# A change to a kernel

A Trainium2 kernel in raw Bass. Each change is traced through the code before it is run; then its result is given, and at the end why.

## The inputs

From the reference program:

~~~python
D_MODEL = 1024
BATCH = 1
SEQ = 512
DEPTH = 1
CHUNK = 64
LEFT_CHUNKS = 8
BAND = (LEFT_CHUNKS + 1) * CHUNK
N_HEADS = 8
HEAD_DIM = 64
D_ATTN = N_HEADS * HEAD_DIM
D_CONV = 512
CONV_K = 31
MAX_REL = 128
D_FF = 2816
FFN_CONV_K = 3
EPS = 1e-6
NEG_INF = -1e30
IN_WIDTHS = (D_ATTN, D_ATTN, D_ATTN, D_CONV, D_CONV, D_MODEL, D_MODEL)
D_IN = D_ATTN * 3 + D_CONV * 2 + D_MODEL * 2
DEPTH_2 = 2
N_MIXERS = 2
PLE_DIM = 256
NEG_BIG = -1e30
A_HEADS = 16
A_KV_HEADS = 4
A_GROUP = A_HEADS // A_KV_HEADS
A_HEAD_DIM = D_MODEL // A_HEADS
A_WIDTH = A_HEADS * A_HEAD_DIM
A_KV_WIDTH = A_KV_HEADS * A_HEAD_DIM
A_IN = A_WIDTH + 2 * A_KV_WIDTH + A_WIDTH
WINDOW = 128
BLOCK = 128
B_HEADS = 16
B_NOPE = 64
B_ROPE = 32
B_VDIM = 64
B_WIDTH = B_HEADS * B_VDIM
Q_LORA = 384
KV_LORA = 256
B_IN = Q_LORA + KV_LORA + B_ROPE + B_WIDTH
ROPE_THETA = 10000.0
Q_BLOCK = 128
N_A = (DEPTH_2 + 1) // 2
N_B = DEPTH_2 // 2
_drawn_inputs = setup_inputs
def setup_inputs(seed=0):
    out = dict(first_inputs(seed))
    for name, value in second_inputs(seed + 1).items():
        if name != "x":
            out[name + "_2"] = value
    return out
def setup_inputs(seed=0):
    import zlib
    import numpy as np
    out = dict(_drawn_inputs(seed))
    spreads = {}
    factors = {'b_ada': 3.992,
     'b_in': 8.0,
     'b_dw_conv': 8.0,
     'b_conv_ln': 8.0,
     'b_conv_o': 8.0,
     'b_dw_ffn': 8.0,
     'norm_g_2': 4.574,
     'a_sink_2': 64.0,
     'b_q_norm_2': 8.0,
     'b_kv_norm_2': 8.0,
     'ple_norm_g_2': 13.875}
    for name, (base, spread) in spreads.items():
        noise = np.random.default_rng([zlib.crc32(name.encode()), seed]).standard_normal(out[name].shape)
        drawn = base * np.exp(spread * noise) if base else spread * noise
        out[name] = __import__('jax').numpy.asarray(drawn.astype(out[name].dtype))
    for name, factor in factors.items():
        out[name] = (out[name] * factor).astype(out[name].dtype)
    return out
~~~

## The kernel

This version passes the check below. Parts that the changes do not touch are left out, as marked.

~~~python
from contextlib import ExitStack
import numpy as np
import concourse.bass as bass
from concourse import mybir
F32 = mybir.dt.float32
F32R = mybir.dt.float32r
ALU = mybir.AluOpType
ACT = mybir.ActivationFunctionType
AX = mybir.AxisListType
P = 128
TOK = 512
D = 1024
KT = D // P
NT = TOK // P
EPS = 1e-6
H1 = 8
# ... lines 17 to 27 left out
A_HEADS, A_KV, A_GROUP = 16, 4, 4
# ... lines 29 to 36 left out
CHW = KT * P
RAW = 2
SLOTS = 4
WEIGHT_LEAD = 3
LIN = 4
# ... lines 42 to 48 left out
CH = {}
N_CHUNKS = 0
for _name, _n in STAGES:
    CH[_name] = N_CHUNKS
# ... lines 53 to 70 left out
def head_order():
    order = []
    for pair in range(A_KV // 2):
        for j in range(A_GROUP):
            order += [2 * pair * A_GROUP + j, (2 * pair + 1) * A_GROUP + j]
    return order
LN_SUM, LN_SUB, LN_SQUARE, LN_SCALE, LN_OUT = 17, 18, 20, 25, 28
ADA_FIRST = 2
TAP_LAG = 10
def tap_sequence():
    order = []
    for k in range(CONV_K + TAP_LAG):
        order += [(f, k) for f in range(2) if k < CONV_K] + ([(2, k - TAP_LAG)] if k >= TAP_LAG else [])
# ... lines 84 to 98 stand in the diff
            order.append(("var", 0))
# ... lines 100 to 107 stand in the diff
        h, t = divmod(i, NT)
# ... lines 109 to 115 stand in the diff
    if h % 2 == 0 and t >= 1:
        pieces.append(("q", h + 2, t - 1, t))
    if h % 2 == 1 and t <= 1:
        pieces.append(("k", h + 1, t, t + 1))
    if h % 2 == 1 and t >= 2:
        pieces.append(("q", h + 2, t - 2, t - 1))
    if h % 2 == 0 and t == 0:
        pieces.append(("q", h + 1, QT - 1, QT))
    pieces = [p for p in pieces if p[1] < B_HEADS and not (h == 0 and t == 0)]
    if t >= 1 and 1 <= h <= B_HEADS:
        pieces.append(("o", h - 1, t - 1, t))
    if t == 0 and h >= 2:
        pieces.append(("o", h - 2, 3, 4))
# ... lines 129 to 131 left out
def mla_tiles():
    order = [("k", 0), ("q", 0)] + [("v", t) for t in range(2 * NT)] + [("q", 1)]
    for i in range(NT * B_HEADS + NT + 1):
        for kind, h, _, end in mla_pieces(*divmod(i, NT)):
# ... lines 136 to 138 left out
def build(nc, t_x, t_w, t_ada, t_vecs, t_ident, t_rope, t_rope_k, t_rel, t_alibi, t_sink, t_p, out, pl_store):
    with ExitStack() as ctx:
# ... lines 141 to 147 left out
        a_hi = nc.alloc_sbuf_tensor_at("a_hi", [P, KT, TOK], F32R, offset=a_at)
        a_lo = nc.alloc_sbuf_tensor_at("a_lo", [P, KT, TOK], F32R, offset=a_at + 4 * KT * TOK)
        z3 = nc.alloc_sbuf_tensor_at("z3", [P, KT, TOK], F32, offset=a_at + 4 * KT * TOK)
        w_raw = sb("w_raw", [P, RAW, CHW])
        w_hi, w_lo = sb("w_hi", [P, SLOTS, CHW], F32R), sb("w_lo", [P, SLOTS, CHW], F32R)
# ... lines 153 to 161 left out
        sq = sb("sq", [P, 2, TOK])
# ... lines 163 to 185 left out
        acc_g = at("acc_g", 104, [P, D])
# ... lines 187 to 211 left out
        z2 = at("z2", 48, [P, KT, TOK])
# ... lines 213 to 234 left out
        ps = ctx.enter_context(nc.psum_tensor("ps", [P, 8, TOK], F32))
# ... lines 236 to 251 left out
        lin_done = sem("lin_done")
# ... lines 253 to 261 left out
        R = h_ready
# ... lines 263 to 266 left out
        def plan(n, s, start=0, per=1):
            first = len(evicted)
            evicted.extend((s, start + per * (j + 1)) for j in range(n))
            return first
        LT = {}
# ... lines 272 to 281 left out
        for kind, j in mixer_tiles():
            tile1[kind, j] = len(evicted)
            evicted.append({"o": (R["o1_half"], j + 1), "l": (tmp_w, tmps_ahead + j + 1), "g": (R["gate_t"], j + 1), "mean": (R["ln_mean"], CT),
# ... lines 285 to 288 left out
        LT["mix"] = plan(KT, R["y_f"])
        up_free = 2
        LT["up"] = len(evicted)
        for i in range(FT):
            evicted += [(R["u_val"], up_free + i + 1), (R["u_gate"], up_free + i + 1)]
        n_up = len(evicted)
        tmps_a = tmps_ahead + H1 // 2 + 2 * KT + FT
# ... lines 296 to 303 stand in the diff
                z_at[j] = len(evicted)
            evicted.append({"z": (R["z_t"], j + 1), "o": ((R["o2_half"], o_full)[j % 2], j // 2 + 1)}[kind])
        for l, s in (("a", 0), ("b", KT)):
            if l == "b":
                LT["b_c"] = len(evicted)
                evicted += [(R["cq"], j + 1) for j in range(QT + KVT)] + [(R["kr"], 1)]
                LT["b_z"] = plan(KT, R["z_tb"])
                tile3 = {}
                for kind, h in mla_tiles():
                    tile3[kind, h] = len(evicted)
                    evicted.append({"v": (R["v_b"], h + 1), "k": (R["k_b"], h + 2), "q": (R["q_t"], h + 1), "l": (R["o3_norm"], h + 1),
                                    "o": (R["o3_half"], h // 2 + 1) if h % 2 == 0 else (o_full, A_HEADS // 2 + h // 2 + 1)}[kind])
            LT[l + "_out"] = plan(KT, R["x_attn"], s)
# ... lines 317 to 335 left out
        full = [(0, NT)] * NT
        n1 = NT * H1
        n2 = n1 + NT * A_HEADS
        attn1 = Attn(H1, 0, lambda h: (qk_hi[half(h), h // 2, :], qk_lo[half(h), h // 2, :]),
# ... lines 340 to 343 left out
        attn2 = Attn(A_HEADS, n1, lambda h: (b_hi[half(h), h // 2, :], b_lo[half(h), h // 2, :]),
# ... lines 345 to 358 left out
            used_at[CH["gates"] + f] = (lin_done, tile1["g", f] + 1)
# ... lines 360 to 399 left out
        def _(pool):
# ... lines 401 to 431 left out
            for k in range(1, CONV_K):
# ... lines 433 to 435 left out
                pool.tensor_tensor(c_acc[:, CT - 1, :], c_acc[:, CT - 1, :], sq[:, k % 2, :], ALU.add).then_inc(conv_step_p, 1)
            for u in range(2 * KT):
# ... lines 438 to 440 left out
                if k:
                    if k > 1:
                        pool.wait_ge(ada_g_used, (KT - 1) * group + k - 1)
                    pool.tensor_tensor(acc[:, :], acc[:, :], ada_g[u % 2][:, :], ALU.add).then_inc(ada_g_used, 1)
# ... lines 445 to 452 left out
            def add_square(name, k):
                if 1 <= k <= KT - 2:
# ... lines 455 to 457 left out
                    pool.tensor_tensor(sq[:, 0, :], sq[:, 0, :], sq[:, 1, :], ALU.add).then_inc(sq_used, 1)
            for u in range(16):
                if u == 0:
                    pool.wait_ge(lin_done, tile1["o", H1 - 1] + 1)
# ... lines 462 to 471 left out
            def add_gated_square(k):
                if 1 <= k <= KT - 2:
# ... lines 474 to 476 left out
                    pool.tensor_tensor(s2[:, 0, :], s2[:, 0, :], s2[:, 1, :], ALU.add).then_inc(s2_used, 1)
            def add_input_square(k):
# ... lines 479 to 481 left out
                pool.tensor_tensor(s0[:, 0, :], s0[:, 0, :], s0[:, k, :], ALU.add).then_inc(s0_used, 1)
# ... lines 483 to 496 left out
            for layer in range(2):
                if layer == 0:
# ... lines 499 to 501 left out
                    for pair in range(A_HEADS // 2):
                        if pair >= 2:
                            pool.wait_ge(m_ready, attn2.n0 + 2 * NT * (pair - 1))
# ... lines 505 to 510 left out
                else:
                    for g in range(16):
                        pool.wait_ge(R["q_t"], g + 1)
                        pool.tensor_tensor(q3_f[64:96, :], q3_f[64:96, :], q3_r[64:96, :], ALU.add).then_inc(R["q_r"], 1)
# ... lines 515 to 528 left out
                pool.wait_ge((R["o2"], R["o3"])[layer], 8)
# ... lines 530 to 535 left out
        def _(pe):
            events, squares = [0], [0]
            def mm3(o, w, r, start, stop, skip=False):
                pe.matmul(o, w[0], r[0], start=start, stop=False, skip_group_check=skip)
                pe.matmul(o, w[0], r[1], start=False, stop=False, skip_group_check=skip)
                return pe.matmul(o, w[1], r[0], start=False, stop=stop, skip_group_check=skip)
            def weights(n):
                pe.wait_ge(w_lo_done, n + 1)
                return w_hi[:, n % SLOTS, :], w_lo[:, n % SLOTS, :]
            def free_bank(tile):
                if tile >= LIN:
                    s, val = (R["y_d"], KT) if n_up <= tile < n_up + LIN else evicted[tile - LIN]
                    pe.wait_ge(s, val)
                return ps[:, tile % LIN, :]
            def cols(w, at, width=P):
                return tuple(part[:, at:at + width] for part in w)
            def tiles(name, n, src, ready=None, base=0, kt=KT, per=1, between=None, first=0):
                for f in range(first, first + n):
                    o = free_bank(LT[name] + f)
                    w = weights(CH[name] + f // per)
                    for k in range(kt):
                        if ready is not None:
                            pe.wait_ge(ready, base + k + 1)
                        m = mm3(o, cols(w, P * (f % per * kt + k)), (src[0][:, k, :], src[1][:, k, :]), k == 0, k == kt - 1)
                    m.then_inc(lin_done, 1)
                    if between is not None:
                        between(f)
# ... lines 563 to 598 left out
            def square_sum(k, n):
# ... lines 600 to 603 left out
                pe.matmul(ps[:, STAT_BANK, :], ones[:, :], sq[:, q % 2, :], start=(k == 0), stop=(k == n - 1)).then_inc(sq_used, 1)
                squares[0] += 1
            def added_squares(name):
# ... lines 607 to 610 left out
                pe.matmul(ps[:, STAT_BANK, :], ones[:, :], sq[:, 0, :], start=True, stop=False).then_inc(sq_used, 1)
                pe.wait_ge(sq_ready, q + KT)
                pe.matmul(ps[:, STAT_BANK, :], ones[:, :], sq[:, 1, :], start=False, stop=True).then_inc(sq_used, 1)
                squares[0] += KT
            def mod_group(g, acc):
                pe.wait_ge(*((ada_g_used, (KT - 1) * (g - 1)) if g in (2, 3) else (ada_used, KT * (g + 1 if g < 2 else g - 1))))
                if g:
                    pe.wait_ge(mod_ready, g)
                for j in range(KT):
                    m = pe.matmul(ps[:, MOD_BANK, j:j + 1], acc[:, P * j:P * j + P], ones[:, 0:1], start=True, stop=True)
                m.then_inc(mod_sum, 1)
            def pair_scores(a, i):
# ... lines 623 to 627 left out
                q = [cols(a.q(h + j), P * t) for j in range(2)]
                k = [cols(a.k(h + j), P * b, P * (e - b)) for j in range(2)]
                for part, (w, r) in enumerate(((0, 0), (0, 1), (1, 0))):
                    for j in range(2):
                        m = pe.matmul(ps[:, S_BANK + j, 0:P * (e - b)], q[j][w], k[j][r], start=(part == 0), stop=(part == 2))
                        if part == 2:
                            m.then_inc(s_done, 1)
            def half_values(a, i):
# ... lines 636 to 641 stand in the diff
                keys = a.over_keys[t // 2]
                for c, (s, t0, t1) in enumerate(keys):
                    r = tuple(pt[:, s, 2 * P * j + P * t0:2 * P * j + P * t1] for pt in a.pt)
                    m = mm3(o[:, P * t0:P * t1], a.v(h, s), r, c == 0, c == len(keys) - 1, skip=True)
                m.then_inc(lin_done if j else v_half, 1)
            def turn(a, i):
                n = a.n0 + i
                if a is attn3:
                    pe.wait_ge(s_free, n - n2 + 1)
                elif a is attn1:
# ... lines 652 to 666 left out
            def pair_attention(a, after, between=None):
                pe.wait_ge(stat_free, events[0])
                for i in range(a.steps + NT + 1):
                    if i < a.steps and i % 2 == 0:
                        pair_scores(a, i)
                    if between is not None:
                        between(i)
                    if 0 <= i - 5 < a.steps and a.step(i - 5)[1] % 2:
                        half_values(a, i - 5)
                    if 0 <= i - 3 < a.steps:
                        turn(a, i - 3)
                    after(i)
                    if a is attn1 and i % 8 == 3 and i >= 11:
                        inverses(a, i // 8 - 1)
            def scores3(h, t):
# ... lines 682 to 686 left out
                mm3(ps[:, S_BANK + n % 2, :], cols(attn3.q(h), P * t), attn3.k(h), True, True).then_inc(s_done, 1)
# ... lines 688 to 710 left out
            A, B = (a_hi, a_lo), (b_hi, b_lo)
            tiles("ple", KT, (p_hi, p_lo), R["p"], kt=PT_K, per=4)
# ... lines 713 to 716 left out
            tiles("ple", KT // 2, p_last, R["p"], PT_K, kt=PT_K, per=4, first=KT)
            mod_group(0, acc_a[:, 0, :])
            tiles("ple", KT // 2, p_last, R["p"], PT_K, kt=PT_K, per=4, first=KT + KT // 2)
            mod_group(1, acc_a[:, 1, :])
            together("glu", A, R["h1"], lags=(0, 0, 1, 3))
            tiles("glu", 8 - LIN, A, first=LIN)
# ... lines 723 to 729 stand in the diff
                    o = ps[:, tile1["g", f] % LIN, :]
                    if k == 0:
                        free_bank(tile1["g", f])
                    m = mm3(o, cols(weights(CH["gates"] + f), P * k), (a_hi[:, k, :], a_lo[:, k, :]), k == 0, k == KT - 1, skip=True)
                    if k == KT - 1:
                        m.then_inc(lin_done, 1)
            def conv_mean():
                o = free_bank(tile1["mean", 0])
# ... lines 738 to 742 left out
            def conv_square(k):
                o = free_bank(tile1["var", 0]) if k == 0 else ps[:, tile1["var", 0] % LIN, :]
                pe.wait_ge(sq_ready, squares[0] + 1)
                m = pe.matmul(o, ones[:, :], sq[:, squares[0] % 2, :], start=(k == 0), stop=(k == CT - 1), skip_group_check=True)
                m.then_inc(sq_used if k < CT - 1 else lin_done, 1)
                squares[0] += 1
# ... lines 749 to 755 stand in the diff
                    conv_square(i - LN_SQUARE - 1)
# ... lines 757 to 764 stand in the diff
                    o = free_bank(LT["ac"] + 2 * f + j)
                    for k in range(CT):
                        if j:
                            pe.wait_ge(R["cv"], k + 1)
                        m = mm3(o, cols(w, P * (CT * j + k)), (src[0][:, k, :], src[1][:, k, :]), k == 0, k == CT - 1)
                    m.then_inc(lin_done, 1)
                if f == 0:
                    mod_group(3, acc_p)
            mod_group(4, acc_b)
            tiles("mix", KT, (y_hi, y_lo), R["y"])
            def residual_sums():
# ... lines 776 to 780 left out
                total(STAT_BANK, sq[:, 0, :], stop=False).then_inc(sq_used, 1)
# ... lines 782 to 784 left out
                total(STAT_BANK, sq[:, 1, :], start=False).then_inc(sq_used, 1)
# ... lines 786 to 825 left out
            for f in reversed(range(KT)):
                for k in range(FT - 3, FT):
# ... lines 828 to 830 left out
                    slot = (CH["down"] + k) % SLOTS
# ... lines 832 to 835 left out
                    elif f == 0:
# ... lines 837 to 839 left out
            together("a_q", A, R["in_a"], lambda j: added_squares("norm_a") if j == 1 else None)
            tiles("a_q", KT - LIN, A, first=LIN)
            tiles("a_k", 2, A)
            pe.wait_ge(rs_ready, 6)
            begin_event()
            for t in range(NT):
# ... lines 846 to 869 stand in the diff
                    free_bank(LT[l + "_out"])
                w = weights(CH[l + "_out"])
# ... lines 872 to 877 stand in the diff
                    out_block(l, src, o_ready, k)
# ... lines 879 to 885 stand in the diff
                else:
                    square_sum(*((f - 1, QT) if f <= QT else (f - 1 - QT, KVT)))
            tiles("b_c", 6, B, R["in_b"], between=lora_norms)
            tiles("b_z", KT, B)
            pe.wait_ge(R["cqn"], QT + KVT)
            pe.wait_ge(R["kr"], 3)
            def project(tile, h, at, src, begin, end, n):
                w = weights(CH["b_h"] + h // 2)
                o = ps[:, tile % LIN, :]
                if begin == 0:
                    free_bank(tile)
                for k in range(begin, end):
                    m = mm3(o, cols(w, P * (at + k)), (src[0][:, k, :], src[1][:, k, :]), k == 0, k == n - 1, skip=True)
# ... lines 899 to 935 left out
        def _(act):
            tmps, sqs, rss, evs, prods = [0], [0], [0], [0], [0]
            def split(n):
                if n >= N_CHUNKS:
                    return
                act.wait_ge(w_land[n % RAW], 16 * (n // RAW + 1))
                if n >= SLOTS:
                    act.wait_ge(*used_at[n - SLOTS])
                act.activation(w_hi[:, n % SLOTS, :], w_raw[:, n % RAW, :], ACT.Copy, scale=chunk_scale(n)).then_inc(w_hi_done, 1)
            def hi_of_tmp(dst, n=None):
                act.wait_ge(tmp_w, tmps[0] + 1)
                act.activation(dst, tmp[:, tmps[0] % 2, :] if n is None else tmp[:, tmps[0] % 2, 0:n], ACT.Copy).then_inc(hi_done, 1)
                tmps[0] += 1
            def square(src, s, val, added=None):
# ... lines 950 to 953 left out
                slot = q % 2 if added is None else min(added, 1)
                act.activation(sq[:, slot, :], src, ACT.Square).then_inc(sq_ready, 1)
# ... lines 956 to 958 left out
            def rsqrt(n):
                if n == D_CONV:
                    act.wait_ge(lin_done, tile1["var", 0] + 1)
                    act.activation(rs[:, rss[0] % 3, :], ps[:, tile1["var", 0] % LIN, :], ACT.Ln, bias=EPS, scale=1.0 / n).then_inc(sq_used, 1)
# ... lines 963 to 1018 left out
            def pair_attention(a, outs, after):
                for i in range(a.steps + 2 * NT):
                    if 0 <= i - 3 < a.steps:
                        pair_turn_hi(a, i - 3)
                    if i < a.steps:
                        exps(a, i)
                    if a is attn2 and 0 <= i - 1 < a.steps:
                        norms(a, i - 1)
                    after(i)
                    if i % 8 == 6 and i >= 14:
                        outs(i // 8 - 1)
# ... lines 1030 to 1056 left out
            def ple_out(j):
                act.wait_ge(lin_done, LT["ple"] + j + 1)
                act.activation(pl_out[:, j, :], ps[:, (LT["ple"] + j) % LIN, :], ACT.Copy).then_inc(R["pl"], 1)
# ... lines 1060 to 1081 left out
            for k in range(KT):
                act.wait_ge(tmp_w, tmps[0] + 1)
                act.activation(a_hi[:, k, :], tmp[:, tmps[0] % 2, :], ACT.Identity, bias=mod[:, k:k + 1]).then_inc(hi_done, 1)
# ... lines 1085 to 1095 left out
            def conv_products(n):
                for k in range(prods[0], min(prods[0] + n, CONV_K)):
# ... lines 1098 to 1101 left out
                    else:
                        if k > 2:
                            act.wait_ge(conv_step_p, k - 2)
                        act.activation(sq[:, k % 2, :], src, ACT.Copy, scale=w).then_inc(conv_prod, 1)
                    prods[0] = k + 1
            for f in range(8):
# ... lines 1108 to 1112 left out
                act.activation(qk_hi[:, f, :], ps[:, (LT["qk"] + f) % LIN, :], ACT.Identity, bias=qk_bias(f)).then_inc(hi_done, 1)
# ... lines 1114 to 1118 left out
            for t in range(NT):
                act.wait_ge(lin_done, LT["v"] + t + 1)
                act.activation(v_hi[:, t, :], ps[:, (LT["v"] + t) % LIN, :], ACT.Copy).then_inc(hi_done, 1)
            conv_products(CONV_K)
            act.wait_ge(R["halves"], 5)
            def gate_tanh1(f):
                if KT <= f < KT + 6:
                    act.wait_ge(s_done, 2 * NT * ((f - KT) // 2 + 1))
                act.wait_ge(lin_done, tile1["g", f] + 1)
                act.activation(x[:, f, :] if f < KT else gate_b[f - KT][:, :], ps[:, tile1["g", f] % LIN, :], ACT.Tanh,
                               bias=halves[:, f:f + 1], scale=0.5).then_inc(R["gate_t"], 1)
            def ada_product(u):
                k = u % KT
                act.wait_ge(ada_g_land[u % 2], 16 * (u // 2 + 1))
                if u == KT:
                    act.wait_ge(conv_step, CONV_K * (CT - 1))
                    act.wait_ge(conv_step_p, CONV_K - 1)
# ... lines 1136 to 1145 stand in the diff
                    for k in range(i - LN_SQUARE, i - LN_SQUARE + 2):
                        square(c_acc[:, k, :], R["ln_mean"], k + 1)
                if i == LN_SQUARE + 4:
                    ln_exp_set()
                    rsqrt(D_CONV)
                if i in (LN_SCALE + 1, LN_SCALE + 3):
                    for k in range(i - LN_SCALE - 1, i - LN_SCALE + 1):
# ... lines 1153 to 1155 left out
                        act.activation(sq[:, k % 2, :], c_acc[:, k, :], ACT.Tanh).then_inc(R["cn_sig"], 1)
            pair_attention(attn1, out1_hi, mixer_step)
# ... lines 1158 to 1205 left out
            with act.Fori(0, FT // 2) as i:
                for pair in range(2):
                    for j in range(2):
# ... lines 1209 to 1212 left out
                        act.activation(w_hi[:, n % SLOTS, :], w_raw[:, n % RAW, :], ACT.Copy).then_inc(w_hi_done, 1)
# ... lines 1214 to 1229 left out
            with act.Fori(0, (FT - 6) // 4) as i:
                for j in range(4):
# ... lines 1232 to 1234 left out
                    act.activation(w_hi[:, n % SLOTS, :], w_raw[:, n % RAW, :], ACT.Copy).then_inc(w_hi_done, 1)
# ... lines 1236 to 1246 left out
            for k in range(KT):
                act.wait_ge(R["x_ffn"], k + 1)
                act.activation(a_hi[:, k, :], x[:, k, :], ACT.Identity, scale=v("norm_a", k)).then_inc(hi_done, 1)
# ... lines 1250 to 1254 left out
            for f in range(KT):
                if f:
                    split(CH["a_q"] + f + LIN)
# ... lines 1258 to 1263 left out
                split(CH["a_v"] + f + WEIGHT_LEAD)
            evs[0] += 1
            for t in range(NT):
                hi_of_tmp(va_hi[:, t, :], 256)
            split(CH["a_z"] + WEIGHT_LEAD)
# ... lines 1269 to 1277 stand in the diff
                    act.activation(sq[:, f % 2, :], z2[:, f, :], ACT.Tanh).then_inc(R["z_sig"], 1)
            pair_attention(attn2, pairs_of(o_pair2, b_hi, o_full), gate_tanh)
            def rest(l, after, nxt):
                i = 0 if l == "a" else 1
                ln_exp_set()
                for k in range(KT):
                    split(CH[l + "_out"] + k + WEIGHT_LEAD)
                    scaled_input(after, f"ple_g{i}", k, R["x_attn"], KT * i + k + 1, k)
                rsqrt(D)
                for k in range(KT):
                    act.wait_ge(R["gt"], KT * i + k + 1)
                    act.activation(gs2[:, k % 2, :], gs2[:, k % 2, :], ACT.Sigmoid).then_inc(R["gsig"], 1)
                    split(CH[l + "_gate"] + k + WEIGHT_LEAD)
                    if k == KT - 1:
                        ln_exp_set()
                    if nxt is not None:
                        act.wait_ge(R["x_ple"], KT * i + k + 1)
                        act.activation(nxt[:, k, :], x[:, k, :], ACT.Identity, scale=v("norm_b", k)).then_inc(hi_done, 1)
                    square(x[:, k, :], R["x_ple"], KT * i + k + 1, k)
                rsqrt(D)
# ... lines 1298 to 1314 left out
            for f in range(KT):
# ... lines 1316 to 1319 left out
                act.activation(sq[:, f % 2, :], z3[:, f, :], ACT.Tanh).then_inc(R["z_sigb"], 1)
            def key_hi(h):
# ... lines 1322 to 1327 left out
                act.activation(k3_hi[0:64, h % 2, :], ps[64 * (h % 2):64 * (h % 2) + 64, tile % LIN, :], ACT.Copy).then_inc(hi_done, 1)
# ... lines 1329 to 1346 left out
            for j in range(2 * NT):
                tile, s = tile3["v", j], slice(TOK * (j // NT), TOK * (j // NT) + TOK)
                act.wait_ge(lin_done, tile + 1)
                act.activation(vb_hi[:, j % NT, s], ps[:, tile % LIN, :], ACT.Copy).then_inc(hi_done, 1)
# ... lines 1351 to 1355 left out
        def _(dve):
            tmps, his, lin, steps, taps, units, rss, evs = [0], [0], [0], [0], [0], [0], [0], [0]
            def split(n):
                if n >= N_CHUNKS:
                    return
                dve.wait_ge(w_hi_done, n + 1)
                raw, hi = w_raw[:, n % RAW, :], w_hi[:, n % SLOTS, :].bitcast(F32)
                if chunk_scale(n) == 1.0:
                    dve.tensor_tensor(w_lo[:, n % SLOTS, :], raw, hi, ALU.subtract).then_inc(w_lo_done, 1)
                else:
                    dve.scalar_tensor_tensor(w_lo[:, n % SLOTS, :], raw, chunk_scale(n), hi, ALU.mult, ALU.subtract).then_inc(w_lo_done, 1)
# ... lines 1367 to 1386 left out
            def mod_unit():
# ... lines 1388 to 1390 left out
                slot, turn = (u % 6, u // 6) if late < 0 else (6 + late % len(ada_b), late // len(ada_b))
                src = ada_a[:, u % 6, :] if late < 0 else ada_b[late % len(ada_b)][:, :]
                acc = acc_a[:, u // 8, :] if u < 16 else acc_b[:, :]
                dve.wait_ge(ada_land[slot], 16 * (turn + 1))
# ... lines 1395 to 1399 left out
                else:
                    dve.wait_ge(ada_used, u)
                    dve.scalar_tensor_tensor(acc, src, c_act[:, k:k + 1], acc, ALU.mult, ALU.add).then_inc(ada_used, 1)
            def mod_group(g):
                grp = (1, 0, *ADA_LATE)[g]
                dve.wait_ge(mod_sum, g + 1)
                dve.tensor_tensor(mod[:, KT * grp:KT * grp + KT], ps[:, MOD_BANK, 0:KT], v("b_ada", KT * grp, KT),
                                  ALU.add).then_inc(mod_ready, 1)
            def gain(i, name, grp, add):
                dve.scalar_tensor_tensor(gvec[:, KT * i:KT * i + KT], mod[:, KT * grp:KT * grp + KT], add, v(name, 0, KT),
                                         ALU.add, ALU.mult).then_inc(gains, 1)
# ... lines 1411 to 1415 left out
            def conv_taps(n):
                for i in range(taps[0], min(taps[0] + n, len(tap_order))):
# ... lines 1418 to 1420 left out
                    if k == 0:
                        dve.wait_ge(R["glu"], f + 1)
                        dve.tensor_scalar(tap_sum(i), src, w, v("b_dw", f), ALU.mult, ALU.add).then_inc(conv_step, 1)
                    else:
                        before = tap_order.index((f, k - 1))
                        dve.wait_ge(conv_step, before + 1)
                        dve.scalar_tensor_tensor(tap_sum(i), src, w, tap_sum(before), ALU.mult, ALU.add).then_inc(conv_step, 1)
            def pair_maxima(a, i):
# ... lines 1429 to 1449 left out
                dve.tensor_tensor_reduce(dst, ps[:, S_BANK + n % 2, 0:w], bias, -1.0, least, ALU.add, ALU.min, col[:, 0, c:c + 1]).then_inc(m_ready, 1)
# ... lines 1451 to 1466 left out
            def invert_sums(a, pair):
                dve.wait_ge(*((s_free, 2 * NT * (pair + 1)) if a is attn3 else (e_done, a.n0 + 2 * NT * (pair + 1))))
# ... lines 1469 to 1489 left out
            def pair_attention(a, half_out, after, pair_lo=None):
                for i in range(a.steps + 2 * NT):
                    if i < a.steps and i % 2 == 0:
                        pair_maxima(a, i)
                    if a is attn2 and 0 <= i - 1 < a.steps:
                        inverse(a, i - 1)
                    if 0 <= i - 3 < a.steps:
                        pair_turn_lo(a, i - 3)
                    if a is attn2 and 0 <= i - 1 < a.steps:
                        norms(a, i - 1)
                    if i < a.steps and i % 2 == 0:
                        pair_maxima(a, i + 1)
                    if i % 4 == 1 and i >= 9:
                        half_out(i // 4 - 2)
                    if a is attn1 and i % 8 == 5 and i >= 13:
                        divide1(i // 8 - 1)
                    after(i)
                    if a is attn1 and i % 8 == 0 and i >= 8 and i <= a.steps:
                        invert_sums(a, i // 8 - 1)
                    if a is attn1 and i % 8 == 1 and i >= 9:
                        spread_inverses(a, i // 8 - 1)
                    if pair_lo is not None and i % 8 == 7 and i >= 15:
                        pair_lo(i // 8 - 1)
# ... lines 1513 to 1553 left out
            def modulated(r, i, grp, ready):
                for k in range(KT + 1):
# ... lines 1556 to 1560 left out
                    if k:
                        his[0] += 1
                        dve.wait_ge(hi_done, his[0])
                        dve.scalar_tensor_tensor(a_lo[:, k - 1, :], tmp[:, (tmps[0] - (2 if k < KT else 1)) % 2, :],
                                                 mod[:, KT * grp + k - 1:KT * grp + k], a_hi[:, k - 1, :].bitcast(F32),
                                                 ALU.add, ALU.subtract).then_inc(ready, 1)
# ... lines 1567 to 1597 left out
            def out1(j):
                src, q = bank(attn1.lin(j)), slice(2 * P * (j % 2), 2 * P * (j % 2) + 2 * P)
                for h in range(2):
                    m = dve.tensor_copy(tmp[half(h), tmps[0] % 2, q], src[half(h), 2 * P * h:2 * P * h + 2 * P])
                m.then_inc(R["o1_half"], 1)
            def out1_lo(pair):
                his[0] += 1
                dve.wait_ge(hi_done, his[0])
# ... lines 1606 to 1613 stand in the diff
                if i in (LN_SUB, LN_SUB + 1):
                    for k in pair:
                        dve.scalar_tensor_tensor(c_acc[:, k, :], bank(tile1["mean", 0]), -1.0 / D_CONV, c_acc[:, k, :], ALU.mult,
                                                 ALU.add).then_inc(R["ln_mean"], 1)
                if i == LN_SCALE:
                    r = wait_rs()
                    for k in range(CT):
                        dve.tensor_tensor(c_acc[:, k, :], c_acc[:, k, :], r, ALU.mult).then_inc(R["cn"], 1)
                if i == LN_SCALE + 1:
                    for k in range(CT):
                        dve.wait_ge(R["cn"], k + 1)
                        dve.tensor_scalar(c_acc[:, k, :], c_acc[:, k, :], halves[:, 2 * KT + k:2 * KT + k + 1],
                                          halves[:, 2 * KT + CT + k:2 * KT + CT + k + 1], ALU.mult, ALU.add).then_inc(R["ch"], 1)
                if i in (LN_OUT, LN_OUT + 2):
                    for k in range(i - LN_OUT, i - LN_OUT + 2):
                        dve.wait_ge(R["cn_sig"], k + 1)
                        dve.scalar_tensor_tensor(c_acc[:, k, :], sq[:, k % 2, :], 1.0, c_acc[:, k, :], ALU.add, ALU.mult).then_inc(R["cs"], 1)
            assert tmps[0] == tmps_ahead
            def divide1(pair):
                inv = bank(attn1.inv(pair))
                dve.wait_ge(R["o1_half"], 2 * pair + 2)
                slot = tmp_slot()
                dve.tensor_tensor(slot, slot, inv, ALU.mult).then_inc(tmp_w, 1)
# ... lines 1637 to 1642 left out
            for f in range(KT):
                split(CH["ac"] + f + WEIGHT_LEAD)
                dve.scalar_tensor_tensor(gprod[:, :], x[:, f, :], 1.0, bank(LT["ac"] + 2 * f), ALU.add, ALU.mult).then_inc(R["gate_a"], 1)
# ... lines 1646 to 1651 left out
                slot = tmp_slot()
                dve.wait_ge(R["gate_a"], f + 1)
                dve.scalar_tensor_tensor(slot, gprod[:, :], 0.5, c_out[f % 2][:, :], ALU.mult, ALU.add).then_inc(tmp_w, 1)
                lo_of_tmp(y_lo[:, f, :], y_hi[:, f, :], R["y"])
            mod_group(4)
            def cross_product(n):
# ... lines 1658 to 1665 left out
                dve.tensor_tensor(dst, ps[:, S3_BANK, :], s3[:, 1, :], ALU.add).then_inc(s3_ready, 1)
# ... lines 1667 to 1690 left out
            dve.tensor_tensor(x_sum[:, :], ps[:, MOD_BANK, :], x_sum[:, :], ALU.add).then_inc(x_sum_ready, 1)
# ... lines 1692 to 1698 left out
            for k in range(KT):
                if k >= 2:
                    dve.wait_ge(R["h2"], k - 1)
                slot = tmp_slot()
                dve.scalar_tensor_tensor(slot, x[:, k, :], gvec[:, 2 * KT + k:2 * KT + k + 1], r2, ALU.mult, ALU.mult).then_inc(tmp_w, 1)
# ... lines 1704 to 1707 left out
                dve.scalar_tensor_tensor(a_lo[:, k, :], slot, mod[:, 3 * KT + k:3 * KT + k + 1], a_hi[:, k, :].bitcast(F32),
                                         ALU.add, ALU.subtract).then_inc(R["h2"], 1)
# ... lines 1710 to 1715 left out
            with dve.Fori(0, FT // 2) as i:
                for pair in range(2):
# ... lines 1718 to 1722 left out
                    for tap in (1, 0):
                        for j, (c, s, u_s, w_at) in enumerate(((c_val, R["cf_val"], R["u_val"], 0), (c_gate[:, :], R["cf_gate"], R["u_gate"], FT))):
# ... lines 1725 to 1728 left out
                            dve.scalar_tensor_tensor(c, u_ff[:, 2 * pair + j, tap:tap + TOK],
                                                     vecs[:, bass.ds(i * 2 + (VO["w_dwf"] + tap * 2 * FT + w_at + pair), 1)],
                                                     c, ALU.mult, ALU.add).then_inc(s, 1)
                    dve.wait_ge(R["gel"], i * 2 + (pair + 1))
                    dve.wait_ge(R["cf_val"], i * 4 + (2 * pair + 2))
                    slot = (t0 + pair) % 2
                    dve.tensor_tensor(tmp[:, slot, :], gel, c_val, ALU.mult).then_inc(tmp_w, 1)
# ... lines 1736 to 1765 left out
            def summed_square(k):
                if 1 <= k <= KT - 2:
                    dve.wait_ge(sq_ready, SQ["norm_a"] + k + 1)
                    dve.wait_ge(sq_used, SQ["norm_a"] + k - 1)
                    dve.tensor_tensor(sq[:, 0, :], sq[:, 0, :], sq[:, 1, :], ALU.add).then_inc(sq_used, 1)
            scaled_y(y_d, 0, 3)
            for k in range(KT):
                dve.wait_ge(dve_step, steps[0])
                dve.tensor_tensor(x[:, k, :], x[:, k, :], y_d[:, k, :], ALU.add).then_inc(R["x_ffn"], 1)
# ... lines 1775 to 1780 left out
            for f in range(KT):
# ... lines 1782 to 1785 left out
                slot = tmp_slot()
                dve.scalar_tensor_tensor(slot, src, HD ** -0.5, r, ALU.mult, ALU.mult).then_inc(tmp_w, 1)
                lo_of_tmp(b_lo[:, f, :], b_hi[:, f, :], R["q_a"])
            for f in range(2):
# ... lines 1790 to 1792 left out
                slot = tmp_slot()
                dve.tensor_tensor(slot, src, r, ALU.mult).then_inc(tmp_w, 1)
# ... lines 1795 to 1800 left out
            for t in range(NT + 1):
# ... lines 1802 to 1806 left out
                if t:
                    slot = (tmps[0] - (2 if t < NT else 1)) % 2
# ... lines 1809 to 1812 left out
            def out2(j):
                pair, q = j // 2, slice(2 * P * (j % 2), 2 * P * (j % 2) + 2 * P)
                if j % 2 == 0:
                    dve.wait_ge(R["z_a"], pair + 1)
                    if pair >= 2:
                        dve.wait_ge(R["o2"], pair - 1)
                src = bank(attn2.lin(j))
                for h in range(2):
                    m = dve.tensor_tensor(o_pair2[half(h), pair % 2, q], src[half(h), 2 * P * h:2 * P * h + 2 * P],
                                          z2[half(h), pair, q], ALU.mult)
                m.then_inc(o_full if j % 2 else R["o2_half"], 1)
            def half_out3(h):
                rows, pair = half(h), h // 2
                if pair >= 2 and h % 2 == 0:
                    dve.wait_ge(R["o3"], pair - 1)
                dve.tensor_tensor(o_pair3[rows, pair % 2, :], bank(attn3.lin(h))[rows, :], z3[rows, pair, :], ALU.mult
# ... lines 1829 to 1842 stand in the diff
                if l == "b":
                    dve.wait_ge(w_lo_done, CH["b_out"] + WEIGHT_LEAD)
                for k in range(KT):
                    split(CH[l + "_out"] + k + WEIGHT_LEAD)
                    dve.tensor_tensor(x[:, k, :], bank(LT[l + "_out"] + k), x[:, k, :], ALU.add).then_inc(R["x_attn"], 1)
                    scaled_lo(after[1], after[0], f"ple_g{i}", k, R["x_attn"], KT * i + k + 1, R["in_g"])
                r = wait_rs()
                for k in range(KT):
                    g = gs2[:, k % 2, :]
                    dve.tensor_tensor(g, bank(LT[l + "_gate"] + k), r, ALU.mult).then_inc(R["gt"], 1)
                    if nxt is not None and k:
                        scaled_lo(nxt[1], nxt[0], "norm_b", k - 1, R["x_ple"], KT * i + k, R["in_b"])
                    dve.wait_ge(R["gsig"], KT * i + k + 1)
                    dve.wait_ge(pl_in, 16 * (i + 1))
                    step(dve.tensor_tensor(pl[:, k, :], pl[:, k, :], g, ALU.mult))
                    dve.tensor_tensor(x[:, k, :], x[:, k, :], pl[:, k, :], ALU.add).then_inc(R["x_ple"], 1)
                    split(CH[l + "_gate"] + k + WEIGHT_LEAD)
                if nxt is not None:
                    scaled_lo(nxt[1], nxt[0], "norm_b", KT - 1, R["x_ple"], KT * i + KT, R["in_b"])
            rest("a", (a_hi, a_lo), (b_hi, b_lo))
            r = wait_rs()
            def lora_inputs(n0_, n_, name, hi, lo_):
                r2 = wait_rs()
                for k in range(n_ + 1):
# ... lines 1867 to 1873 left out
                    if k:
                        slot = (tmps[0] - (2 if k < n_ else 1)) % 2
# ... lines 1876 to 1891 left out
            dve.tensor_tensor(kr_f[64:96, :], kr_f[64:96, :], kr_r[64:96, :], ALU.add).then_inc(R["kr_sum"], 1)
# ... lines 1893 to 1897 left out
            def gate_z(f):
                dve.wait_ge(R["z_sigb"], f + 1)
                dve.scalar_tensor_tensor(z3[:, f, :], sq[:, f % 2, :], 1.0, z3[:, f, :], ALU.add, ALU.mult).then_inc(R["z_b"], 1)
# ... lines 1901 to 1959 left out
def _weight_stream(i):
# ... lines 1961 to 1993 left out
    order = head_order()
# ... lines 1995 to 2028 left out
    return np.eye(P, dtype=np.float32), rope * np.float32((B_NOPE + B_ROPE) ** -0.5), rope, alibi
def kernel(**inputs):
# ... lines 2031 to 2055 left out
    args = [nc.dram_tensor(n, a.shape, mybir.dt.from_np(a.dtype), kind="ExternalInput").ap() for n, a in arrays.items()]
    args.append(nc.dram_tensor("out_0", (P, KT, TOK), F32, kind="ExternalOutput").ap())
# ... lines 2058 to 2062 left out
~~~

## The check

Each version is built for the chip and then run in the instruction-level simulator with its race detector on. The run must end, and the outputs must be finite and agree with the reference within bounds. A version can fail by a data race, a semaphore race, a deadlock, NaN or inf, wrong values, a read of memory that it has not written, or a refusal by the build. The simulator fills memory that was never written with NaN and refuses most reads of bytes that still belong to an earlier tile.

## Change 1, to the kernel above

~~~diff
--- before.py
+++ after.py
@@ -84,15 +84,21 @@
     return order
 GLU_TAPS, QK_TAPS, V_TAPS = 10, 3, 5
 FIRST_TAPS = 2 * GLU_TAPS + 8 * QK_TAPS + 4 * V_TAPS
+MIXER_STEPS = NT * H1 + NT + 1
+LAST_BLOCKS, FULL_STEPS = 4, 16
 def mixer_blocks(i):
-    return [divmod(4 * i + b, KT) for b in range(4)] if i < NT * H1 else []
+    full, inside = FULL_STEPS, 2 * KT * KT - LAST_BLOCKS
+    begin, end = (4 * j if j <= full else min(4 * full + (inside - 4 * full) * (j - full) // (MIXER_STEPS - full) + (LAST_BLOCKS if j > MIXER_STEPS else 0), 2 * KT * KT)
+                  for j in (i, i + 1))
+    return [divmod(b, KT) for b in range(begin, end)]
 def mixer_tiles():
     order = []
-    for i in range(NT * H1 + NT + 1):
+    for i in range(MIXER_STEPS + 1):
         h, t = divmod(i, NT)
-        if t == 0 and 2 <= h <= H1 + 1:
+        order += [("g", f) for f, k in mixer_blocks(i)[0:2] if k == KT - 1]
+        if t == 0 and 2 <= h <= H1 + 1 and i < MIXER_STEPS:
             order.append(("o", h - 2))
-        order += [("g", f) for f, k in mixer_blocks(i) if k == KT - 1]
+        order += [("g", f) for f, k in mixer_blocks(i)[2:] if k == KT - 1]
         if i == LN_SUM:
             order.append(("mean", 0))
         if i == LN_SQUARE + 3:
@@ -100,8 +106,10 @@
         if i % 8 == 3 and i >= 11:
             order.append(("l", i // 8 - 1))
     return order
+Z_AHEAD = KT // 2
+OUT_BLOCKS = 6
 def gate_piece(i):
-    return divmod(i, KT) if 0 <= i < KT * (KT - 1) else None
+    return divmod(i + Z_AHEAD, KT) if 0 <= i < KT * KT - Z_AHEAD else None
 def banded_tiles():
     order = []
     for i in range(NT * A_HEADS + NT + 1):
@@ -109,7 +117,7 @@
         if t == 0 and 2 <= h <= A_HEADS + 1:
             order.append(("o", h - 2))
         if gate_piece(i) is not None and gate_piece(i)[1] == KT - 1:
-            order.append(("z", gate_piece(i)[0] + 1))
+            order.append(("z", gate_piece(i)[0]))
     return order
 def mla_pieces(h, t):
     pieces = []
@@ -296,8 +304,7 @@
         LT["a_q"] = plan(KT, tmp_w, tmps_a)
         LT["a_k"] = plan(2, R["k_a"])
         LT["a_v"] = plan(NT, R["v_a"])
-        LT["a_z"] = plan(1, R["z_t"])
-        tile2, z_at = {}, {0: LT["a_z"]}
+        tile2, z_at = {}, {}
         for kind, j in banded_tiles():
             tile2[kind, j] = len(evicted)
             if kind == "z":
@@ -636,6 +643,8 @@
                 pe.wait_ge(pt_ready, a.n0 + i + 1)
                 (h, t), j = a.step(i), i % 2
                 tile = a.lin(h // 2 * 2 + t // 2)
+                if a is attn1 and i == 2:
+                    pe.wait_ge(R["v"], NT)
                 if j == 0:
                     free_bank(tile)
                 o = ps[:, tile % LIN, 2 * P * j:2 * P * j + 2 * P]
@@ -723,7 +732,6 @@
             tiles("qk", 8, A)
             token_tiles(LT["v"], CH["v"], 4, A, D_ATTN, KT)
             pe.wait_ge(R["qk"], 8)
-            pe.wait_ge(R["v"], NT)
             pe.wait_ge(conv_step, FIRST_TAPS)
             def gate_blocks(blocks):
                 for f, k in blocks:
@@ -749,7 +757,7 @@
             def first_gates(i):
                 gate_blocks(mixer_blocks(i)[0:2])
             def mixer_rest(i):
-                gate_blocks(mixer_blocks(i)[2:4])
+                gate_blocks(mixer_blocks(i)[2:])
                 if i == LN_SUM:
                     conv_mean()
                 if i in (LN_SQUARE + 1, LN_SQUARE + 3):
@@ -757,8 +765,9 @@
                     conv_square(i - LN_SQUARE)
             pair_attention(attn1, mixer_rest, first_gates)
             pe.wait_ge(pt_ready, n1)
+            gate_blocks(mixer_blocks(MIXER_STEPS))
+            mod_group(2, acc_g)
             pe.wait_ge(R["o1"], H1 // 2)
-            mod_group(2, acc_g)
             for f in range(KT):
                 w = weights(CH["ac"] + f)
                 for j, src in enumerate(((qk_hi, qk_lo), (cv_hi, cv_lo))):
@@ -846,24 +855,17 @@
                 m = pe.transpose(ps[:, STAT_BANK, P * t:P * t + P], rs[:, 5 % 3, P * t:P * t + P], ident[:, :])
             m.then_inc(R["rcol_t"], 1)
             token_tiles(LT["a_v"], CH["a_v"], 2, A, 256, KT)
-            tiles("a_z", 1, A)
+            def z_block(f, k):
+                if k == 0:
+                    free_bank(z_at[f])
+                m = mm3(ps[:, z_at[f] % LIN, :], cols(weights(CH["a_z"] + f), P * k), (a_hi[:, k, :], a_lo[:, k, :]), k == 0, k == KT - 1, skip=True)
+                if k == KT - 1:
+                    m.then_inc(lin_done, 1)
+            for k in range(Z_AHEAD):
+                z_block(0, k)
             pe.wait_ge(R["q_a"], KT)
             pe.wait_ge(R["k_a"], 2)
             pe.wait_ge(R["v_a"], NT)
-            def gate_block(i):
-                piece = gate_piece(i)
-                if piece is None:
-                    return
-                f, k = piece[0] + 1, piece[1]
-                if k == 0:
-                    free_bank(z_at[f])
-                    weights(CH["a_z"] + f)
-                slot = (CH["a_z"] + f) % SLOTS
-                m = mm3(ps[:, z_at[f] % LIN, :], cols((w_hi[:, slot, :], w_lo[:, slot, :]), P * k),
-                        (a_hi[:, k, :], a_lo[:, k, :]), k == 0, k == KT - 1)
-                if k == KT - 1:
-                    m.then_inc(lin_done, 1)
-            pair_attention(attn2, gate_block)
             def out_block(l, src, o_ready, k):
                 pe.wait_ge(o_ready, k + 1)
                 if k == 0:
@@ -872,6 +874,12 @@
                 m = mm3(ps[:, LT[l + "_out"] % LIN, :], cols(w, P * k), (src[0][:, k, :], src[1][:, k, :]), k == 0, k == KT - 1, skip=True)
                 if k == KT - 1:
                     m.then_inc(lin_done, 1)
+            def gate_block(i):
+                if gate_piece(i) is not None:
+                    z_block(*gate_piece(i))
+                elif 0 < i - KT * KT + Z_AHEAD <= OUT_BLOCKS:
+                    out_block("a", B, R["o2"], i - KT * KT + Z_AHEAD - 1)
+            pair_attention(attn2, gate_block)
             def rest(l, src, after, o_ready, begun):
                 pe.wait_ge(pt_ready, n2 if l == "a" else n2 + 16 * NT)
                 for k in range(begun, KT):
@@ -879,7 +887,7 @@
                 tiles(l + "_out", KT - 1, src, first=1)
                 added_squares(l + "_out")
                 tiles(l + "_gate", KT, after, R["in_g"], 0 if l == "a" else KT)
-            rest("a", B, A, R["o2"], 0)
+            rest("a", B, A, R["o2"], OUT_BLOCKS)
             def lora_norms(f):
                 if f == 0:
                     added_squares("a_gate")
@@ -1136,10 +1144,12 @@
                 act.activation(ada_g[u % 2][:, :] if k else (acc_g, acc_p)[u // KT][:, :], ada_g[u % 2][:, :], ACT.Copy,
                                scale=c_act[:, k:k + 1]).then_inc(ada_g_prod, 1)
             def mixer_step(i):
-                if i % 2 == 0 and 2 <= i <= 4 * KT:
-                    gate_tanh1(i // 2 - 1)
-                if i % 2 == 0 and i < 4 * KT:
-                    split(CH["gates"] + i // 2 + WEIGHT_LEAD)
+                for f, k in mixer_blocks(i - 1) if i else ():
+                    if k == KT - 1:
+                        gate_tanh1(f)
+                for f, k in mixer_blocks(i):
+                    if k == 0:
+                        split(CH["gates"] + f + WEIGHT_LEAD)
                 if i % 2 == 1 and 0 <= (i - ADA_FIRST) // 2 < 2 * KT and i >= ADA_FIRST:
                     ada_product((i - ADA_FIRST) // 2)
                 if i in (LN_SQUARE, LN_SQUARE + 2):
@@ -1269,9 +1279,9 @@
             act.wait_ge(sink_in, 16)
             def gate_tanh(i):
                 f, k = divmod(i, KT)
-                if k == 1 and f + 1 < KT:
+                if k == Z_AHEAD + 1 and f + 1 < KT:
                     split(CH["a_z"] + f + 1 + WEIGHT_LEAD)
-                if k == 2 and f < KT:
+                if k == Z_AHEAD + 2 and f < KT:
                     act.wait_ge(R["z_t"], f + 1)
                     if f >= 2:
                         act.wait_ge(R["z_a"], f - 1)
@@ -1606,8 +1616,9 @@
                 dve.scalar_tensor_tensor(qk_lo[:, pair, :], tmp[:, (tmps[0] - 1) % 2, :], v("b_in", BI_V + pair),
                                          qk_hi[:, pair, :].bitcast(F32), ALU.add, ALU.subtract).then_inc(R["o1"], 1)
             def mixer_step(i):
-                if i % 2 == 0 and i < 4 * KT:
-                    split(CH["gates"] + i // 2 + WEIGHT_LEAD)
+                for f, k in mixer_blocks(i):
+                    if k == 0:
+                        split(CH["gates"] + f + WEIGHT_LEAD)
                 assert taps[0] >= FIRST_TAPS
                 conv_taps(2)
                 pair = range(2 * ((i - LN_SUB) % 2), 2 * ((i - LN_SUB) % 2) + 2)
@@ -1829,14 +1840,15 @@
                                   ).then_inc(R["o3_half"] if h % 2 == 0 else o_full, 1)
             def gate_tile(i):
                 f, k = divmod(i, KT)
-                if k == 0 and f < KT:
+                if k == Z_AHEAD and f < KT:
                     dve.wait_ge(lin_done, z_at[f] + 1)
                     dve.scalar_tensor_tensor(z2[:, f, :], ps[:, z_at[f] % LIN, :], 0.5, r, ALU.mult, ALU.mult).then_inc(R["z_t"], 1)
-                if k == 2 and f + 1 < KT:
+                if k == Z_AHEAD + 2 and f + 1 < KT:
                     split(CH["a_z"] + f + 1 + WEIGHT_LEAD)
-                if k == 4 and f < KT:
-                    dve.wait_ge(R["z_sig"], f + 1)
-                    dve.scalar_tensor_tensor(z2[:, f, :], sq[:, f % 2, :], 1.0, z2[:, f, :], ALU.add, ALU.mult).then_inc(R["z_a"], 1)
+                if k == 0 and f:
+                    dve.wait_ge(R["z_sig"], f)
+                    dve.scalar_tensor_tensor(z2[:, f - 1, :], sq[:, (f - 1) % 2, :], 1.0, z2[:, f - 1, :], ALU.add, ALU.mult
+                                             ).then_inc(R["z_a"], 1)
             pair_attention(attn2, out2, gate_tile)
             def rest(l, after, nxt):
                 i = 0 if l == "a" else 1
~~~

### Trace

1. Hunks in order.
- `mixer_blocks`/`mixer_tiles`: gate blocks are respaced over 37 steps plus a remainder. This alters the `tile1` indices, hence lin banks and `lin_done` values.
- `Z_AHEAD`, `OUT_BLOCKS`, `gate_piece`, `banded_tiles`: z tiles shift by four blocks, and z0 joins `tile2`/`z_at`.
- Plan: `LT["a_z"]` is dropped.
- `half_values`: takes over the wait on `R["v"]`.
- `mixer_rest` runs `[2:]`. After attention come the last gate blocks, then `mod_group(2, acc_g)` before the `R["o1"]` wait.
- `z_block`, `gate_block`, `out_block`: z0 is half done early, and six out blocks run inside attn2. `rest("a", ..., OUT_BLOCKS)` follows.
- ACT and DVE `mixer_step`: the splits and `gate_tanh1` follow the blocks.
- ACT `gate_tanh` and DVE `gate_tile`: phases shift by four; `z_a` moves to `k == 0`.

2. Block arithmetic. MIXER_STEPS = 32+4+1 = 37 and `inside` = 124. For j ≤ 16 the start is 4j; after that it is 64 + 60(j−16)//21. Starts from 16 are 64, 66, 69, 72, 75, 78, 81, 84, 86, 89, 92, 95, 98, 101, 104, 106, 109, 112, 115, 118, 121, 124. For j=38 the value is 64+62+4, clipped to 128. Step 37 therefore holds blocks 124 to 127. All 128 blocks occur once, and steps 38 and 39 are empty.

3. Gate completions (block 8f+7). g0..g7 fall at steps 1, 3, ..., 15. g8 falls at 18 (third block), g9 at 21 (second), g10 at 24 (second), g11 at 27 (first), g12 at 29 (third), g13 at 32 (third), g14 at 35 (second), g15 at 37. Does the planned order equal PE's `lin_done` order? PE runs `between` (`[0:2]`), then `half_values`, then `after` (`[2:]`, mean, var), then `inverses`. The plan lists `[0:2]`, then "o", then `[2:]`, mean, var, "l". At step 24 g10 precedes o4 in both; at 32 o6 precedes g13 in both; at 27 and 35 g precedes l. The orders are the same.

4. Could a tile open before the tile four earlier is evicted, with that eviction waiting on PE later? Relative indices: o2 11, mean 12, g8 13, l1 14, o3 15, g9 16, var 17, g10 18, o4 19, g11 20, l2 21, o5 22, g12 23, o6 24, g13 25, g14 26, l3 27, o7 28, g15 29.
- g9 opens at step 19 and needs mean, finished at 17; DVE subtracts at 18 and 19.
- g10 opens at 21 and needs l1, whose `divide1` is also at DVE 21. That DVE step needs `turn(18)`, which PE issues at 21 before `after`, so no cycle.
- var opens at 21 and needs g8, read by ACT at 19.
- g12 opens at 27 and needs o4, read at DVE 25.
- o5 opens at 27 and needs g10, ACT 25.
- g13 opens at 30 and needs l2, DVE 29.
- o6 opens at 31 and needs g11, ACT 28.
- o7 opens at 35 and needs o6, DVE 33; l3 needs g12, ACT 30.
- g15 opens at 35 and needs g13, ACT 33.

Every opener needs only work that depends on PE operations already issued.

5. Weight slots. ACT's `split(CH["gates"] + f + WEIGHT_LEAD)` waits for g(f−1). For f=10 (step 21), 11 (24), 12 (27) and 15 (35) that tile ends in the same PE step, in `first_gates`. PE at that point needs nothing from the same ACT step. DVE splits the same f after `w_hi_done`. Sixteen splits occur, the last being gates+18, two past the first "ac" chunk, and DVE then continues at `CH["ac"] + f + WEIGHT_LEAD`. The sequence has no gap.

6. `gate_tanh1` reads `mixer_blocks(i - 1)`. g15 is therefore read at ACT step 38, inside the 40-step loop. PE issues step 37 after `pt_ready` reaches n1, which the turns meet by step 35. The `s_done` waits for f=8..13 reach at most 24, long since met.

7. The removed `pe.wait_ge(R["v"], NT)`: who reads V first? `half_values` runs at odd t. Scores pair two heads on even i, so steps 0 and 1 are t=0 and the first reader is i=2, exactly where the new wait sits, ahead of `free_bank` and the matmul. The lin banks of the v tiles are guarded by `free_bank(g0..)`; the v plan line is left out. The conv wait stays in place.

8. `mod_group(2, acc_g)` now precedes `R["o1"]`. Its own waits remain (`ada_g_used` 7, `mod_ready` 2). Could MOD_BANK still hold a turned tile being read? `pe.wait_ge(pt_ready, n1)` stands before it, covering all turns. The bank choice in `turn` and `inverses` is not printed. DVE consumes `mod_sum` by count, and no work needed by it lies behind the o1 wait. The `ac` matmuls that read `qk_hi` still follow `R["o1"]`.

9. attn2 z tiles. `gate_piece(0)` = (0,4) and `gate_piece(59)` = (7,7); blocks (0,0..3) run first, so 64 blocks are complete. z_f ends at i=8f+3 and o_j at 4j+8, never in the same step. Indices: z0 0, z_f 3f−1, o_2m 3m+1, o_(2m−1) 3m, but o15 23. z0 opens on the bank of the first a_v tile via `free_bank`. z2 (5) opens at 12 and needs o0, read at DVE 9. z3 opens at 20 and needs o2, DVE 17. o3 (6) opens at 19 and needs z1, DVE 12. o5 (9) opens at 27 and needs z2, DVE 20. All close.

10. Phases on ACT and DVE. DVE scales z_f at i=8f+4, ACT takes tanh at 8f+6, DVE writes `z_a` for f at 8f+8. For f=7 these are 60, 62, 64, within 72 steps. `k == 0 and f` reaches f=8 at most (i=64), giving z2[7]. `out2(2p)` waits `z_a` p+1 at 8p+9, one DVE step after it is issued; p=7 gives 65 after 64. ACT's rewrite of `sq[:, f % 2]` waits `z_a` f−1, issued at 8f−8. The later squares on `sq` follow `R["x_attn"]`, which DVE increments after step 64.

11. z weight splits. ACT at 8f+5 loads chunk f+4 over chunk f's slot, whose tile ended at 8f+3; DVE follows at 8f+6. f=6 yields a_z+10, and `rest` continues at a_out+3 = a_z+11. The `used_at` lines for a_z are left out.

12. Early out blocks run at i=61..66 for k=0..5. Index 24 needs z7 (20), evicted at DVE 60. The open o13..o15 are 21, 22, 23, hence other banks. The out tile's weights (a_z+8) were split around step 37. `R["o2"]` reaching 6 needs pair 5, whose hi ACT writes at 54; Pool's part does not depend on PE 66. `rest` continues with k=6 and 7, so `start` and `stop` each occur once. The page on PSUM in the Trainium skill says `first_mm` clears bits over the bank holding the output; with separate banks, the interleaved groups leave each other alone.

13. a_hi/a_lo are read until step 37 and, in attn2, until 59. ACT itself waits for g15, and the next a_hi write in `rest` follows `x_attn`, which follows the out tile. The earlier reads are covered.

14. Weighing. No fault follows from printed lines. The riskiest new access is the MOD_BANK write ahead of `R["o1"]`, closed by `pe.wait_ge(pt_ready, n1)`; next is the out tile opened inside attn2, closed by `free_bank` on z7's `R["z_t"]`. The forecast is a pass, with residual doubt about the unprinted bank and `used_at` lines.

Verdict before the run: it passes the check (chance of passing: 85 in 100).

### Result

The version deadlocked.

~~~text
DeadlockException: Deadlock detected!
simulate(): machine quiescent with 9 timeline(s) still parked — deadlock:
  Core 0: DVE waits for ACT, ACT waits for PE, PE waits for DVE.
  The program has branches, so an instruction said to be still to come may never run.
  Core 0: DVE is stuck at I-11145 (TensorTensor, kernel.py:1493): pt_hi_done (Sem178) is 16 and must be >= 17. ACT I-8601 (Activation, kernel.py:1017) would add 1, but comes 1 instruction after I-8600, where ACT is stuck; 143 more instructions would add to it.
  Core 0: ACT is stuck at I-8600 (EventSemaphore, just before kernel.py:1017): t_done (Sem177) is 16 and must be >= 17. PE I-2062 (Matmult, kernel.py:668) would add 1, but comes 21 instructions after I-2038, where PE is stuck; 143 more instructions would add to it.
  Core 0: PE is stuck at I-2038 (EventSemaphore, just before kernel.py:546): ready_ln_mean (Sem191) is 2 and must be >= 4. DVE I-11149 (TensorScalarPtr, kernel.py:1627) would add 1, but comes 2 instructions after I-11145, where DVE is stuck; 1 more instruction would add to it.
  Core 0: SP is stuck at I-13534 (FusedRegOps, just before kernel.py:397): w_lo_done (Sem119) is 36 and must be >= 37. PL I-618 (TensorTensor, kernel.py:527) would add 1, but comes 150 instructions after I-382, where PL is stuck; 109 more instructions would add to it.
  Core 0
~~~

## Trying a fix

The printed message, cut after SP's line, shows PE in `free_bank` wanting `ready_ln_mean` 4 with 2 present. DVE lacks `pt_hi_done` 17, and ACT lacks `t_done` 17, the turn of step 16. `mixer_blocks(19)` is 72 to 74, so `first_gates` opens g9 in PE step 19, ahead of `turn(16)`. The new spacing puts mean at index 12 and g9 at 16, so g9 waits for `(R["ln_mean"], CT)`. DVE makes increments 3 and 4 in `mixer_step(19)`, after `pair_turn_lo(16)`: a cycle. Step 4 listed both as step 19 and missed the order inside it. A repair can finish the mean's eviction by DVE step 18. The mean closes in PE step 17, so all four subtractions fit there and the spacing stays. No other mixer opener in `first_gates` needs same-step work.

~~~diff
--- before.py
+++ after.py
@@ -1622,7 +1622,6 @@
                 assert taps[0] >= FIRST_TAPS
                 conv_taps(2)
-                pair = range(2 * ((i - LN_SUB) % 2), 2 * ((i - LN_SUB) % 2) + 2)
-                if i in (LN_SUB, LN_SUB + 1):
-                    for k in pair:
+                if i == LN_SUB:
+                    for k in range(CT):
                         dve.scalar_tensor_tensor(c_acc[:, k, :], bank(tile1["mean", 0]), -1.0 / D_CONV, c_acc[:, k, :], ALU.mult,
                                                  ALU.add).then_inc(R["ln_mean"], 1)
~~~

DVE step 18 needs only `turn(15)` and scores from PE step 18, so `ln_mean` reaches 4 before PE needs it in step 19. The increments keep their order and total, and ACT's squares still wait by count. `lin_done` for the mean covers the finished `c_acc` tiles. The remaining openers, recounted for attn1 and attn2, need earlier work or work reachable after the turn. A fault behind left-out lines, such as DMA slot waits, remains possible because the run stopped early. Chance of passing: 84 in 100.

The patched version passed the check.

The pass confirms that g9 can open in PE step 19 once all four `ln_mean` increments come in DVE step 18; the patched version was not run on a chip. The patch cures the cycle and keeps the change whole, giving up the split of the subtractions over two DVE steps. Moving block 72 into `mixer_rest`, behind `turn(16)`, is another place to mend; it was not run. "DVE step 18 needs only `turn(15)` and scores from PE step 18" leaves out the mean's `lin_done`.

## Why change 1 failed

The deciding rule is the code's: each engine meets its waits in its own program order, so a tile opened before a turn may depend on no work that waits for that turn, nor on work that stands behind such a wait on its own engine.

Before the change `g8` ended at step 17, ahead of mean (12, 13). Then mean + 4 was `g10`, which opened at step 20, after `turn(16)` had been issued.

A chip would hang too. The Trainium skill's page on debugging hangs lists an unsatisfiable set of semaphore waits as a usual cause.

The trace in hindsight. Step 4 went wrong. It had the right numbers, "g9 opens at step 19 and needs mean, finished at 17; DVE subtracts at 18 and 19", yet concluded "Every opener needs only work that depends on PE operations already issued." For `g9` that is false, because the order within step 19 was not traced.

The step did this work for `g10`, noting that `turn(18)` is issued before `after`. But block 80 is the third of step 21 and runs in `mixer_rest`, while block 72 is the first of step 19 and runs in `first_gates`. PE's lines `between(i)`, `half_values`, `turn(a, i - 3)`, `after(i)`, beside DVE's `pair_turn_lo(a, i - 3)` ahead of `after(i)`, showed the cycle before the run.

Step 14 repeated the error in "No fault follows from printed lines." and ranked a MOD_BANK write and the early out tile as the riskiest places. Neither is part of the cycle, and the patched version passes with both left as they were.

To carry over. When work is respaced over the steps of a software pipeline, recompute which tile waits on which eviction. Wherever the evicting instruction falls in the same step as the wait or in a later one, trace the order of the instructions on every engine of the chain.
